# A change to a kernel

A Trainium2 kernel in raw Bass for eight cores. Each change is traced through the code before it is run; then its result is given, and at the end why.

## The inputs

From the reference program:

~~~python
D_MODEL = 1024
BATCH = 32
SEQ = 256
DEPTH = 1
DEC_BATCH = 8
DEC_SEQ = 1024
PAST_LEN = 256
GRID_W = 64
N_HEADS = 8
N_KV_HEADS = 2
HEAD_DIM = 64
GROUP = N_HEADS // N_KV_HEADS
ATTN_W = N_HEADS * HEAD_DIM
KV_W = N_KV_HEADS * HEAD_DIM
WINDOW = 128
ATTN_SCALE = HEAD_DIM ** -0.5
ROPE_BASE = 10000.0
ROPE_PAIRS_AXIS = HEAD_DIM // 4
D_RNN = 512
N_RNN_BLOCKS = 8
RNN_BLOCK = D_RNN // N_RNN_BLOCKS
CONV_W = 4
CONV_LEFT = 2
RG_C = 8.0
D_MIX = ATTN_W + D_RNN
D_IN = ATTN_W + 2 * KV_W + 2 * D_RNN
N_MOD = 6
PEER_HEADS = 8
N_KEYS = 128
N_EXPERTS = N_KEYS * N_KEYS
PEER_DQ = 256
PEER_TOPK = 16
PEER_BLOCK = 128
EPS = 1e-6
def setup_inputs(seed: int = 0) -> dict:
    key = jax.random.key(seed)
    ks = jax.random.split(key, 32)
    f32 = jnp.float32
    nrm = lambda k, shape, s: jax.random.normal(k, shape, f32) * s
    a0 = jax.random.uniform(ks[13], (DEPTH, 2, D_RNN), f32, 0.9, 0.999)
    sig = a0 ** (1.0 / RG_C)
    rg_lambda = jnp.log(sig) - jnp.log1p(-sig)
    return {
        "x_prompt": nrm(ks[0], (BATCH, SEQ, D_MODEL), 1.0),
        "x_sample": nrm(ks[1], (DEC_BATCH, DEC_SEQ, D_MODEL), 1.0),
        "cache_k": nrm(ks[2], (DEC_BATCH, DEPTH, PAST_LEN, N_KV_HEADS, HEAD_DIM), 1.0),
        "cache_v": nrm(ks[3], (DEC_BATCH, DEPTH, PAST_LEN, N_KV_HEADS, HEAD_DIM), 1.0),
        "state_rnn": nrm(ks[4], (DEC_BATCH, DEPTH, 2, D_RNN), 0.5),
        "c": nrm(ks[5], (DEC_BATCH, D_MODEL), 1.0),
        "c_ctx": nrm(ks[6], (D_MODEL,), 1.0),
        "w_mod": nrm(ks[7], (DEPTH, D_MODEL, N_MOD * D_MODEL), 0.5 * D_MODEL ** -0.5),
        "b_mod": nrm(ks[8], (DEPTH, N_MOD * D_MODEL), 0.02),
        "g_norm_mix": 1.0 + nrm(ks[9], (DEPTH, D_MODEL), 0.1),
        "g_norm_ffn": 1.0 + nrm(ks[10], (DEPTH, D_MODEL), 0.1),
        "w_in": nrm(ks[11], (DEPTH, D_MODEL, D_IN), D_MODEL ** -0.5),
        "conv_w": nrm(ks[12], (DEPTH, CONV_W, D_RNN), CONV_W ** -0.5),
        "conv_b": nrm(ks[14], (DEPTH, D_RNN), 0.02),
        "rg_w_a": nrm(ks[15], (DEPTH, 2, N_RNN_BLOCKS, RNN_BLOCK, RNN_BLOCK), RNN_BLOCK ** -0.5),
        "rg_b_a": nrm(ks[16], (DEPTH, 2, D_RNN), 0.02),
        "rg_w_i": nrm(ks[17], (DEPTH, 2, N_RNN_BLOCKS, RNN_BLOCK, RNN_BLOCK), RNN_BLOCK ** -0.5),
        "rg_b_i": nrm(ks[18], (DEPTH, 2, D_RNN), 0.02),
        "rg_lambda": rg_lambda,
        "attn_sink": nrm(ks[19], (DEPTH, N_HEADS), 0.5),
        "w_out": nrm(ks[20], (DEPTH, D_MIX, D_MODEL), D_MIX ** -0.5),
        "peer_w_query": nrm(ks[21], (DEPTH, D_MODEL, PEER_HEADS, PEER_DQ), D_MODEL ** -0.5),
        "peer_sub_keys": nrm(ks[22], (DEPTH, PEER_HEADS, 2, N_KEYS, PEER_DQ // 2), (PEER_DQ // 2) ** -0.5),
        "peer_u": nrm(ks[23], (DEPTH, N_EXPERTS, D_MODEL), D_MODEL ** -0.5),
        "peer_v": nrm(ks[24], (DEPTH, N_EXPERTS, D_MODEL), PEER_HEADS ** -0.5),
        "g_final": 1.0 + nrm(ks[25], (D_MODEL,), 0.1),
    }
~~~

## The kernel

This version passes the check below. Parts that the changes do not touch are left out, as marked.

~~~python
import numpy as np
from contextlib import ExitStack
import concourse.bass as bass
import concourse.mybir as mybir
from concourse.bass_utils import run_bass_kernel_spmd
F32 = mybir.dt.float32
BF16 = mybir.dt.bfloat16
I32 = mybir.dt.int32
U32 = mybir.dt.uint32
AF = mybir.ActivationFunctionType
ALU = mybir.AluOpType
AX = mybir.AxisListType
NCORES = 8
D = 1024
KC = 8
# ... lines 16 to 22 left out
NEXP = 16384
NG = 4
TPG = 4
TG = TPG * 128
NBLK = 128
GC = 8
NCH = NBLK // GC
LAG = 1
AT_NORM = lambda k: 2 + 6 * k
AT_QUERY = lambda c: 28 + 4 * c
# ... lines 33 to 39 stand in the diff
    def __init__(self, nc, es, at, final):
        self.nc, self.es, self.at, self.final = nc, es, at, final
        self.sem = {}
        self.count = {}
        self.passed = {}
    def _get(self, name):
        if name not in self.sem:
            self.sem[name] = self.es.enter_context(self.nc.semaphore("s_" + name))
            self.count[name] = 0
        return self.sem[name]
    def then_inc(self, inst, name, key=None, by=1):
        inst.then_inc(self._get(name), by)
        self.count[name] += by
        self.at[(name, key)] = self.count[name]
    def wait_ge(self, eng, name, key=None):
        value = self.at[(name, key)] if self.final else self.at.get((name, key), 1)
        if self.passed.get((eng.engine, name), 0) < value:
            eng.wait_ge(self._get(name), value)
            self.passed[(eng.engine, name)] = value
# ... lines 59 to 71 left out
def emit(at, final):
    nc = bass.Bass("TRN2", target_bir_lowering=False)
    def din(name, shape, dt=F32):
        return nc.dram_tensor(name, list(shape), dt, kind="ExternalInput").ap()
    def dout(name, shape, dt=F32):
        return nc.dram_tensor(name, list(shape), dt, kind="ExternalOutput").ap()
# ... lines 78 to 110 left out
    wq16_d = nc.dram_tensor("wq16_scr", [2048, D], BF16, kind="Internal").ap()
    gate_d = nc.dram_tensor("gate_scr", [NG, 16, 128, 128 * 32], BF16, kind="Internal").ap()
    mods_d = nc.dram_tensor("mods_scr", [2, 6144], F32, kind="Internal").ap()
    x1_d = nc.dram_tensor("x1_scr", [2048, D], F32, kind="Internal").ap()
    pe, act, dve, pool, sp = nc.tensor, nc.scalar, nc.vector, nc.gpsimd, nc.sync
    with ExitStack() as es:
        S = Sems(nc, es, at, final)
        def ps(stack, name, shape, dt=F32):
            return stack.enter_context(nc.psum_tensor("pp_" + name, list(shape), dt))
        def sb(stack, name, shape, dt=F32):
            return stack.enter_context(nc.sbuf_tensor("sb_" + name, list(shape), dt))
# ... lines 122 to 130 left out
        sinkT = sb(es, "sinkT", [128, 8])
        esink = sb(es, "esink", [128, 8])
        stT = sb(es, "stT", [128, 8])
        rgs = sb(es, "rgs", [128, 24])
        hb = sb(es, "hb", [128, 16])
        rgtmp = sb(es, "rgtmp", [128, 8])
        Gb = sb(es, "Gb", [128, D])
        SHb = sb(es, "SHb", [128, D])
        GAb = sb(es, "GAb", [128, D])
# ... lines 140 to 151 stand in the diff
            S.then_inc(sp.dma_start(out=fvec[:], in_=fv_d), "c_fvec", by=16)
            S.then_inc(sp.dma_start(out=sinkT[:], in_=sink_d), "c_sink", by=16)
            S.then_inc(sp.dma_start(out=stT[:], in_=stT_d), "c_st", by=16)
            S.then_inc(sp.dma_start(out=cT[:], in_=cT_d), "c_cT", by=16)
            S.then_inc(sp.dma_start(out=bmod2[:], in_=bmod_d.to_broadcast([2, 6144])), "c_bmod", by=16)
            wmod_v = wmod_d.rearrange("(kc p) n -> p kc n", p=128)
            def load_wm(nb):
                if nb >= 4:
                    S.wait_ge(sp, "mods_mm", nb - 4)
                for hf in range(2):
                    S.then_inc(sp.dma_start(out=wm[nb % 4][:, hf * 4:(hf + 1) * 4, :],
                                      in_=wmod_v[:, hf * 4:(hf + 1) * 4, nb * 512:(nb + 1) * 512]),
                         f"wm{nb % 4}", nb, by=16)
            for nb in range(3):
                load_wm(nb)
# ... lines 167 to 173 stand in the diff
                S.then_inc(sp.dma_start(out=mods_d[:, nb * 512:(nb + 1) * 512], in_=mrow[nb % 2][:]),
                     f"mods_out{nb % 2}", nb, by=16)
        def act_mods():
            S.wait_ge(act, "c_sink")
            S.then_inc(act.activation(out=esink[:], in_=sinkT[:], func=AF.Exp), "act_const", "esink")
            S.wait_ge(act, "c_fvec")
            S.then_inc(act.activation(out=rgtmp[:], in_=fvec[:, 36:44], func=AF.Exp, scale=-1.0), "act_const", "exp")
            S.wait_ge(act, "act_const", "exp")
            S.then_inc(act.activation(out=rgtmp[:], in_=rgtmp[:], func=AF.Ln, bias=1.0, scale=1.0), "act_const", "softplus")
            S.wait_ge(act, "c_cT")
            S.then_inc(act.activation(out=sgT[:], in_=cT[:], func=AF.Sigmoid), "act_const", "sgT")
        def dve_mods():
# ... lines 186 to 188 left out
            for nb in range(12):
                S.wait_ge(dve, "mods_mm", nb)
                if nb >= 2:
                    S.wait_ge(dve, f"mods_out{nb % 2}", nb - 2)
                S.then_inc(dve.tensor_tensor(out=mrow[nb % 2][:], in0=psP[nb % 2][0:2, :],
                                       in1=bmod2[:, nb * 512:(nb + 1) * 512], op=ALU.add), "mods_row", nb)
        def pe_mods():
            S.wait_ge(pe, "dve_const", "sT")
            for nb in range(12):
                S.wait_ge(pe, f"wm{nb % 4}", nb)
                if nb >= 2:
                    S.wait_ge(pe, "mods_row", nb - 2)
                for kc in range(KC):
                    mm = pe.matmul(psP[nb % 2][0:2, :], lhsT=sT[:, 2 * kc:2 * kc + 2], rhs=wm[nb % 4][:, kc, :],
                                   start=(kc == 0), stop=(kc == KC - 1))
                S.then_inc(mm, "mods_mm", nb)
        def mods_over(eng):
            S.wait_ge(eng, "mods_out0", 10)
            S.wait_ge(eng, "mods_out1", 11)
        def sp_load_mods(which, stage, ga=True, pro=True):
            base = 0 if stage == "A" else 3 * D
            gsrc = gmix_d if stage == "A" else gffn_d
            def row(off):
                return mods_d[which:which + 1, base + off:base + off + D].to_broadcast([128, D])
            if ga:
                S.then_inc(sp.dma_start(out=GAb[:], in_=row(2 * D)), "m_ga", (stage, which), by=16)
            if pro:
                S.then_inc(sp.dma_start(out=SHb[:], in_=row(0)), "m_sh", (stage, which), by=16)
                S.then_inc(sp.dma_start(out=Gb[:], in_=row(D)), "m_g", (stage, which), by=16)
                S.then_inc(sp.dma_start(out=gtmp[:], in_=gsrc.to_broadcast([128, D])), "m_gt", (stage, which), by=16)
# ... lines 219 to 224 left out
        hm = sb(esA, "hm", [128, KC, 1024], BF16)
# ... lines 226 to 231 left out
        PT = [sb(esA, f"PT{i}", [128, 5, 512], BF16) for i in range(2)]
        xr = sb(esA, "xr", [128, 4, 1036])
        gy = sb(esA, "gy", [128, 4, 1024], BF16)
# ... lines 235 to 243 left out
        w_in = sb(esA, "w_in", [128, KC, D_IN], BF16)
        w_out = sb(esA, "w_out", [128, KC, D], BF16)
        rgw = sb(esA, "rgw", [128, 16, 128])
        wsw = sb(esA, "wsw", [128, KC, 640], BF16)
# ... lines 248 to 259 left out
        xo = [v for buf in (qT, gy) for v in [buf[:].bitcast(F32).rearrange("p a b -> p (a b)")[:, i * D:(i + 1) * D] for i in range(2)]]
        xo += [buf[:, i, :] for buf in (rg_t, rg_g) for i in range(2)]
# ... lines 262 to 264 left out
        def pool_mixer():
            S.then_inc(pool.dma_start(out=identb[:], in_=ident_d), "c_identb", by=16)
            S.wait_ge(pool, "mods_mm", 8)
            win_v = win_d.rearrange("(kc p) n -> p kc n", p=128)
            for kc in range(KC):
                S.then_inc(pool.dma_start(out=w_in[:, kc, :], in_=win_v[:, kc, :]), "w_in", by=16)
            mods_over(pool)
# ... lines 272 to 274 left out
            wsw_v = wsw_d.rearrange("(kc p) n -> p kc n", p=128)
            for kc in range(0, KC, 4):
                S.then_inc(pool.dma_start(out=wsw[:, kc:kc + 4, :], in_=wsw_v[:, kc:kc + 4, :]), "wsw", by=16)
            wout_v = wout_d.rearrange("(kc p) n -> p kc n", p=128)
            for kc in range(KC):
                S.then_inc(pool.dma_start(out=w_out[:, kc, :], in_=wout_v[:, kc, :]), "w_out", by=16)
            S.then_inc(pool.dma_start(out=mask2[:], in_=mask_d.rearrange("p (a b) -> p a b", a=2)), "c_mask", by=16)
            S.then_inc(pool.dma_start(out=ckT[:], in_=ckT_d), "c_ckT", by=16)
            cv_v = cv_d.rearrange("(kt p) (k d) -> p kt k d", p=128, k=2)
            S.wait_ge(pool, "filled", "cvz")
            for kvh in range(2):
                S.then_inc(pool.dma_start(out=cvz[:, :, kvh, 0:64], in_=cv_v[:, :, kvh, :]), "c_cvz", by=16)
# ... lines 287 to 299 stand in the diff
            S.then_inc(pool.dma_start(out=uv16_d[rows, i % 2 * D:(i % 2 + 1) * D], in_=src[rows, :]), f"conv{i // 4}", by=16)
        def load_x(s, tl):
            r = s * 8 + tl
            if r >= NXT:
                S.wait_ge(sp, "xn", ((r - NXT) // 8, (r - NXT) % 8))
            src = xs_d if s else xp_d
# ... lines 306 to 312 stand in the diff
            S.then_inc(sp.dma_start(out=cosT[:], in_=cos_d), "c_cos", by=16)
            S.then_inc(sp.dma_start(out=sinT[:], in_=sin_d), "c_sin", by=16)
            sp_load_mods(0, "A", pro=False)
            for s in range(2):
                if s == 0:
                    for t in range(8):
                        S.wait_ge(sp, "kv", (0, t))
                        S.then_inc(sp.dma_start(out=nk_d[t * 128:(t + 1) * 128, :], in_=kvf[t % 4][:, 0:128]), f"o_kv{t % 4}", ("k", t), by=16)
                        S.then_inc(sp.dma_start(out=nv_d[t * 128:(t + 1) * 128, :], in_=kvf[t % 4][:, 128:256]), f"o_kv{t % 4}", ("v", t), by=16)
                    S.wait_ge(sp, "dve_mod", ("A", 0))
                    S.wait_ge(sp, "xn", (0, 7))
                    sp_load_mods(1, "A", ga=False)
# ... lines 325 to 341 left out
                if s == 0:
                    sp_load_mods(1, "A", pro=False)
# ... lines 344 to 346 left out
        def units(s):
            u = [("xr", nb, ch) for nb in range(2) for ch in range(4)]
            u += [("gy", nb, ch) for nb in range(2) for ch in range(4)]
            for nb in range(2):
                for p in range(5):
                    u += [("q", nb, p)] + ([("qs", nb, p)] if s else [])
# ... lines 353 to 358 left out
        def wait_unit(eng, s, unit):
            what, i, j = unit
            if what == "v":
                S.wait_ge(eng, "kv", (s, i))
            elif what in ("q", "qs"):
                S.wait_ge(eng, "qk", (s, unit))
            else:
                S.wait_ge(eng, what, (s, i, j))
        def main_items(s):
            return [u for u in units(s) if u[0] not in ("xr", "qs")] + [("att", it, 0) for it in range(16)]
        AT_RG = lambda ch: 4 + 9 * ch
        def slots_of(s, b):
            if s == 0:
                return [(i, b // 2 * 2 + i, False) for i in range(2)]
            return [(i, b - 1 + i, False) for i in (0, 2, 1) if 0 <= b - 1 + i < 8] + [(3, 0, True), (4, 1, True)]
# ... lines 374 to 380 stand in the diff
                pe_out(s)
        def pe_unit(s, x):
            what, i, j = units(s)[x]
            if x >= 2:
                wait_unit(pe, s, units(s)[x - 2])
            elif s == 1:
                S.wait_ge(pe, "o_mul", (0, 6, x))
            bank = psP[x % 2]
            if what == "v":
                c0 = 512 if s == 0 else 640
                for kc in range(KC):
                    mm = pe.matmul(bank[:, 0:768 - c0], lhsT=hm[:, kc, i * 128:(i + 1) * 128], rhs=w_in[:, kc, c0:768],
                                   start=(kc == 0), stop=(kc == KC - 1))
            else:
                w = wsw if what == "qs" else w_in
                c0 = {"xr": 768, "gy": 1280, "q": 0, "qs": 0}[what] + j * 128
                for kc in range(KC):
                    mm = pe.matmul(bank[:], lhsT=w[:, kc, c0:c0 + 128], rhs=hm[:, kc, i * 512:(i + 1) * 512],
                                   start=(kc == 0), stop=(kc == KC - 1))
            S.then_inc(mm, "pj", (s, x))
        def pe_scores(s, it):
            b, kvh = it // 2, it % 2
            rows = slice(kvh * 64, kvh * 64 + 64)
            for sl in slots_of(s, b):
                n = score_list(s).index((it, sl))
# ... lines 406 to 409 left out
                S.then_inc(pe.matmul(psS_A[n % 3][:], lhsT=keys[rows, kt * 128:(kt + 1) * 128], rhs=qT[rows, :, b * 128:(b + 1) * 128],
                                     start=True, stop=True), "sc", (s, n))
        def pe_values(s, it):
            b, kvh = it // 2, it % 2
            sls = slots_of(s, b)
            S.wait_ge(pe, "p_exp", (s, score_list(s).index((it, sls[-1]))))
            if s == 1:
                S.wait_ge(pe, "p_mask", it)
            if it >= 2:
                S.wait_ge(pe, "att_o", (s, it - 2))
            for p in range(4):
                for n, (place, kt, cached) in enumerate(sls):
                    vals = cvz if cached else vz
                    mm = pe.matmul(psP[it % 2][:, p * 65:(p + 1) * 65], lhsT=PT[it % 2][:, place, p * 128:(p + 1) * 128],
                                   rhs=vals[:, kt, kvh, :], start=(n == 0), stop=(n == len(sls) - 1))
            S.then_inc(mm, "pv", (s, it))
        def pe_turn(s, b):
# ... lines 427 to 429 left out
            elif s == 1:
# ... lines 431 to 434 left out
        def pe_front(s):
            def turn_in(tl):
                S.wait_ge(pe, "xn", (s, tl))
                if tl >= 2:
                    S.wait_ge(pe, "hm", (s, tl - 2))
                for kc in range(KC):
                    tp = pe.transpose(psSb[tl % 2][:, kc * 128:(kc + 1) * 128], xn[tl % 2][:, kc * 128:(kc + 1) * 128], identb[:])
# ... lines 442 to 445 left out
            S.wait_ge(pe, "hm", (s, 3))
# ... lines 447 to 449 left out
            S.wait_ge(pe, "hm", (s, 7))
# ... lines 451 to 482 left out
        def pe_rg(s):
            for ch in range(4):
                for k, (d, gate) in enumerate([(0, 0), (0, 1), (1, 0), (1, 1)]):
                    yield AT_RG(ch) + k - 1
                    S.wait_ge(pe, "xc", (s, ch))
                    for half in range(2):
                        if k > 0 or ch > 0:
                            S.wait_ge(pe, "rg_tanh", (s, ch, k - 1, half) if k > 0 else (s, ch - 1, 3, half))
                        elif s == 1:
# ... lines 492 to 496 left out
        def pe_out(s):
# ... lines 498 to 500 left out
            for tl in range(8):
                for half in range(2):
                    if tl >= 2:
                        S.wait_ge(pe, "o_mul", (s, tl - 2, half))
                    for mc in range(KC):
                        mix = hm[:, mc, tl * 128:(tl + 1) * 128] if mc < 4 else rnn16[:, mc - 4, tl * 128:(tl + 1) * 128]
                        mm = pe.matmul(out_bank(tl, half)[:], lhsT=mix, rhs=w_out[:, mc, half * 512:(half + 1) * 512],
                                       start=(mc == 0), stop=(mc == KC - 1))
                    S.then_inc(mm, "omm", (s, tl, half))
            if s == 0:
                S.wait_ge(pe, "c_ident")
                S.wait_ge(pe, "rnn", (3, 1))
                S.then_inc(pe.transpose(psT[0:32, 0:128], rnn_o[:].rearrange("p a b c -> p (a b c)"), ident[:]), "rnn_tp")
        def act_stats(xt, st, name, key):
            ss, rt, _ = st
            S.then_inc(act.activation(out=junk_act[:], in_=xt[:], func=AF.Square, accum_out=ss[:]), name + "_ss", key)
# ... lines 517 to 523 stand in the diff
            what, i, j = units(s)[x]
            bank = psP[x % 2]
            S.wait_ge(act, "pj", (s, x))
            cols = slice(i * 512, (i + 1) * 512)
            if what == "xr":
                S.wait_ge(act, *(("xr_pad",) if s else ("filled", "xr")))
                if s == 0:
                    dst, src = xr_seq[:, j, 2 * i:2 * i + 2, 2:258], bank[:].rearrange("p (s t) -> p s t", s=2)
                else:
                    dst, src = xr[:, j, 2 + i * 512:514 + i * 512], bank[:]
                S.then_inc(act.activation(out=dst, in_=src, func=AF.Copy), "xr", (s, i, j))
            elif what == "gy":
                if s == 1:
                    residual_over(act, 0, (2, 3))
                S.then_inc(act.activation(out=gy[:, j, cols], in_=bank[:], func=AF.Gelu_apprx_tanh), "gy", (s, i, j))
            elif what == "q":
                S.then_inc(act.activation(out=kT[:, cols] if j == 4 else qT[:, j, cols], in_=bank[:], func=AF.Copy), "qk", (s, ("q", i, j)))
            elif what == "v":
# ... lines 542 to 547 left out
                S.then_inc(act.activation(out=vz[:, i, :, 0:64], in_=v.rearrange("p (k d) -> p k d", k=2), func=AF.Copy), "kv", (s, i))
        def act_front(s):
            def stats(tl):
                r = s * 8 + tl
                S.wait_ge(act, f"xt{r % NXT}", r)
                if tl >= 2:
                    S.wait_ge(act, "st_rs", (s, tl - 2))
                act_stats(xt[r % NXT], st[tl % 2], "st", (s, tl))
            def hm_copy(tl):
                S.wait_ge(act, "tp", (s, tl))
                S.then_inc(act.activation(out=hm[:, :, tl * 128:(tl + 1) * 128],
# ... lines 559 to 567 stand in the diff
                act_unit(s, x)
                hm_copy(4 + x)
            for x in range(4, 8):
                act_unit(s, x)
            if s == 1:
                S.wait_ge(act, "rnn_tp")
                S.then_inc(act.activation(out=rnn_t[:], in_=psT[0:32, 0:128], func=AF.Copy), "rnn_t")
            rg = Side(act_rg(s))
            for t, item in enumerate(main_items(s)):
                what, i, j = item
                if what == "att":
                    for sl in slots_of(s, i // 2):
                        n = score_list(s).index((i, sl))
                        S.wait_ge(act, "sc", (s, n))
                        if i >= 2:
                            S.wait_ge(act, "pv", (s, i - 2))
# ... lines 584 to 587 left out
                elif not (s == 1 and what == "q"):
# ... lines 589 to 592 left out
        def act_turned(s, b):
            S.wait_ge(act, "ot_tp", (s, b))
            S.then_inc(act.activation(out=hm[:, 0:4, b * 128:(b + 1) * 128],
                                      in_=psTb[:, 0:512].rearrange("p (c t) -> p c t", c=4), func=AF.Copy), "att_h", (s, b))
        def act_rg(s):
            S.wait_ge(act, "dve_const", "hb")
            for ch in range(4):
                for k, (d, gate) in enumerate([(0, 0), (0, 1), (1, 0), (1, 1)]):
# ... lines 601 to 605 left out
                    elif s == 1:
# ... lines 607 to 612 left out
                                                  bias=hb[:, gate * 8 + fi:gate * 8 + fi + 1]), "rg_tanh", (s, ch, k, half))
                    if gate == 1:
                        S.wait_ge(act, "rg_tanh", (s, ch, k - 1, 1))
                        S.then_inc(act.activation(out=rg_t[:, d, :], in_=rg_a[:, d, :], func=AF.Exp, scale=rgs[:, 8 + fi:9 + fi],
                                                  bias=rgs[:, 16 + fi:17 + fi]), "rg_exp", (s, ch, d, 0))
                        S.wait_ge(act, "rg_exp", (s, ch, d, 0))
                        S.then_inc(act.activation(out=rg_a[:, d, :], in_=rg_a[:, d, :], func=AF.Exp, scale=rgs[:, fi:fi + 1],
                                                  bias=rgs[:, fi:fi + 1]), "rg_exp", (s, ch, d, 1))
                yield AT_RG(ch) + 5
# ... lines 622 to 628 stand in the diff
            S.then_inc(dve.tensor_scalar(out=rgs[:, 16:24], in0=rgtmp[:], scalar1=-8.0, scalar2=LN_QUARTER, op0=ALU.mult, op1=ALU.add),
                       "dve_const", "rgsq")
            S.wait_ge(dve, "c_fvec")
            S.then_inc(dve.tensor_scalar(out=hb[:], in0=fvec[:, 20:36], scalar1=0.5, scalar2=None, op0=ALU.mult), "dve_const", "hb")
            for s in range(2):
                dve_front(s)
                dve_out(s)
        def dve_front(s):
            if s == 1:
# ... lines 638 to 640 left out
            dve_load_mods(s, "A")
            S.wait_ge(dve, "m_sh", ("A", s))
            S.wait_ge(dve, "dve_mod", ("A", s))
            for tl in range(8):
# ... lines 645 to 650 left out
                S.then_inc(dve.scalar_tensor_tensor(out=x[:], in0=x[:], scalar=rstd[:, 0:1], in1=Gb[:], op0=ALU.mult, op1=ALU.mult),
                           "xn", ("gain", s, tl))
                S.wait_ge(dve, "xn", ("gain", s, tl))
                if tl >= 2:
                    S.wait_ge(dve, "tp", (s, tl - 2))
                elif s == 1:
                    S.wait_ge(dve, "tp", (0, 6 + tl))
                S.then_inc(dve.tensor_tensor(out=xn[tl % 2][:], in0=x[:], in1=SHb[:], op=ALU.add), "xn", (s, tl))
            if s == 1:
# ... lines 660 to 665 stand in the diff
                what, i, j = item
                if what == "att":
                    if i == 0:
                        dve_mask(s, 0)
                    if i < 15:
                        dve_mask(s, i + 1)
                    dve_att(s, i)
                elif s == 1 and what == "q":
                    x = units(s).index(item)
# ... lines 675 to 678 left out
                    else:
                        S.wait_ge(dve, "pv", (0, 15))
                        residual_over(dve, 0, (0, 1))
                    S.wait_ge(dve, "pj", (s, x))
                    S.then_inc(dve.tensor_tensor(out=rt1[:], in0=psP[x % 2][:], in1=cosT[:, cols], op=ALU.mult), "qk", (s, ("q", i, j)))
                    S.wait_ge(dve, "pj", (s, x + 1))
                    S.then_inc(dve.tensor_tensor(out=rt2[:], in0=psP[(x + 1) % 2][:], in1=sinT[:, cols], op=ALU.mult), "qk", (s, ("qs", i, j)))
                    S.wait_ge(dve, "qk", (s, ("qs", i, j)))
# ... lines 687 to 689 left out
        def dve_mask(s, it):
            if s == 0:
                return
            edge = [sl for sl in slots_of(s, it // 2) if sl[0] in (0, 2)]
            for sl in edge:
                S.wait_ge(dve, "p_exp", (s, score_list(s).index((it, sl))))
                pt = PT[it % 2][:, sl[0], :].rearrange("p (h q) -> p h q", h=4)
                m = dve.tensor_tensor(out=pt, in0=pt, in1=mask2[:, sl[0] // 2, :].unsqueeze(1).to_broadcast([128, 4, 128]), op=ALU.mult)
            S.then_inc(m, "p_mask", it)
        def dve_att(s, it):
            b, kvh = it // 2, it % 2
            S.wait_ge(dve, "act_const", "esink")
            S.wait_ge(dve, "pv", (s, it))
            o = psP[it % 2][:, 0:260].rearrange("p (h x) -> p h x", h=4)
            if it > 0 or s > 0:
                S.wait_ge(dve, "att_o", (s, it - 1) if it > 0 else (0, 15))
            S.then_inc(dve.tensor_tensor(out=den[:], in0=o[:, :, 64], in1=esink[:, kvh * 4:kvh * 4 + 4], op=ALU.add), "den", ("sum", s, it))
            S.wait_ge(dve, "den", ("sum", s, it))
            S.then_inc(dve.reciprocal(out=den[:], in_=den[:]), "den", ("rec", s, it))
            S.wait_ge(dve, "den", ("rec", s, it))
            if b >= 2:
                S.wait_ge(dve, "ot_tp", (s, b - 2))
            elif s == 1:
                S.wait_ge(dve, "ot_tp", (0, 6 + b))
            S.then_inc(dve.tensor_tensor(out=ob[b % 2][:, kvh * 256:(kvh + 1) * 256].rearrange("p (h x) -> p h x", h=4), in0=o[:, :, 0:64],
                                         in1=den[:].unsqueeze(2).to_broadcast([128, 4, 64]), op=ALU.mult), "att_o", (s, it))
        def dve_rg(s):
            S.wait_ge(dve, "c_st")
            for ch in range(4):
# ... lines 719 to 723 left out
                elif s == 1:
# ... lines 725 to 766 left out
                S.wait_ge(dve, "gy", (s, 1, 3))
                if s == 1:
                    S.wait_ge(dve, "omm", (0, 7, 1))
                S.then_inc(dve.tensor_tensor(out=rnn16[:, ch, 0:1024], in0=rg_g[:, 0, :], in1=gy[:, ch, :], op=ALU.mult), "rg_out", (s, ch))
        def dve_out(s):
            S.wait_ge(dve, "m_ga", ("A", s))
# ... lines 773 to 792 left out
        h2T = [sb(esB, f"h2T{i}", [128, KC, TG], BF16) for i in range(2)]
        U = [sb(esB, f"U{i}", [128, KC, 128], BF16) for i in range(4)]
        V = [sb(esB, f"V{i}", [128, GC, 512], BF16) for i in range(3)]
        Wc = [sb(esB, f"Wc{i}", [128, 16, GC, 32], BF16) for i in range(2)]
        gl = [sb(esB, f"gl{i}", [128, 2, TG], BF16) for i in range(2)]
        P = [sb(esB, f"P{i}", [128, GC, TG], BF16) for i in range(2)]
# ... lines 799 to 802 left out
        wq = [sb(esB, f"wq{i}", [128, KC, 128], BF16) for i in range(2)]
# ... lines 804 to 829 left out
        Wst = [sb(esB, f"Wst{i}", [128, 128, 32], BF16) for i in range(2)]
# ... lines 831 to 834 left out
        psR = ps(es, "psR", [128, 512])
        psS = ps(es, "psS", [128, 512])
        psRb = psR[:].bitcast(BF16)
# ... lines 838 to 850 left out
        def passes(block, route, final):
            first = [Side(r) for r in route(0)]
            for h in range(2 * NBLK):
                for r in first:
                    r.run(h)
            for r in first:
                r.run(1 << 30)
            ahead = []
            behind = None
            for n in range(N_ALL + GC):
                g, blk = n // NBLK, n % NBLK
                if blk == 0:
                    for r in ahead:
                        r.run(1 << 30)
                    ahead = [Side(r) for r in route(g + 1)] if g + 1 < NG else []
                    behind = Side(final(g - 1)) if g > 0 else None
                for half in range(2):
                    block(n, half)
                    if behind:
                        behind.run(2 * blk + half)
                    for r in ahead:
                        r.run(2 * blk + half)
            if behind:
                behind.run(1 << 30)
        def x1_tile(g, k):
            return x1t[:] if g else acc[:, k, :]
        def sp_experts():
            mixer_over(sp)
            S.then_inc(sp.dma_start(out=GFb[:], in_=gfin_d.to_broadcast([128, D])), "c_gfb", by=16)
            sp_load_mods(0, "B")
            def load_u(n):
                if n >= 4:
                    S.wait_ge(sp, "umm", n - 4)
                b = n % NBLK
                S.wait_ge(sp, f"conv{b // 16}")
                S.then_inc(sp.dma_start(out=U[n % 4][:], in_=uv16_d[b * 128:(b + 1) * 128, 0:D].rearrange("p (k e) -> p k e", k=KC)),
# ... lines 887 to 892 stand in the diff
                r = (ch % NCH) * GC * 128
                S.wait_ge(sp, f"conv{ch % NCH // 2}")
                S.then_inc(sp.dma_start(out=V[i][:], in_=uv16_d[r:r + GC * 128, D + half * 512:D + (half + 1) * 512]
                                        .rearrange("(b j) d -> j b d", j=128)), f"V{i}", (ch, half), by=16)
            def load_w(ch):
                g = ch // NCH
                if ch >= 2:
                    S.wait_ge(sp, "pm", (ch - 2) * GC + GC - 1)
                for i in range(2):
                    S.wait_ge(sp, f"o_W{i}", (g, 14 + i))
# ... lines 903 to 912 stand in the diff
            for n in range(NG * NBLK):
                if n + 3 < NG * NBLK:
                    load_u(n + 3)
                ch = n // GC
                if n % GC == 1:
                    load_v(ch, 0)
                if n % GC == 5:
                    load_v(ch, 1)
                if n % GC == (6 if (ch + 1) % NCH == 0 else 2) and ch + 1 < NG * NCH:
# ... lines 922 to 931 stand in the diff
            yield 0
            if g == 2:
                S.wait_ge(pool, "h2b", (1, TPG - 1))
                S.wait_ge(pool, "dve_mod", ("B", 0))
                row = mods_d[1:2, 3 * D:6 * D]
                S.then_inc(pool.dma_start(out=SHb[:], in_=row[:, 0:D].to_broadcast([128, D])), "m_sh2", by=16)
                S.then_inc(pool.dma_start(out=Gb[:], in_=row[:, D:2 * D].to_broadcast([128, D])), "m_g2", by=16)
            for k in range(TPG):
                yield max(0, AT_NORM(k) - 3)
                t = g * TPG + k
                if g > 0 and k > 0:
                    S.wait_ge(pool, "h2b", (g, k - 1))
                elif g > 0:
                    S.wait_ge(pool, "h2b", (g - 1, TPG - 1))
                S.then_inc(pool.dma_start(out=x1_tile(g, k), in_=x1_d[t * 128:(t + 1) * 128, :]), f"x1t{k}", g, by=16)
            if g == 0:
# ... lines 948 to 962 stand in the diff
                t = g * TPG + k
                if t > 0:
                    S.wait_ge(pool, "yt", ("add", (t - 1) // TPG, (t - 1) % TPG))
                S.then_inc(pool.dma_start(out=xf[:], in_=x1_d[t * 128:(t + 1) * 128, :]), "xf", (g, k), by=16)
                yield AT_FINAL(k) + 3
                S.wait_ge(pool, "yt", (g, k))
                dst = ys_d[(t - NTP) * 128:(t - NTP + 1) * 128, :] if t >= NTP else yp_d[t * 128:(t + 1) * 128, :]
                S.then_inc(pool.dma_start(out=dst, in_=yt[:]), "o_y", (g, k), by=16)
                if g == 1 and k == TPG - 1:
                    S.wait_ge(pool, "yt", ("ga", g, k))
# ... lines 973 to 979 stand in the diff
                t = g * TPG + k
                S.wait_ge(pe, "c_identb")
                S.wait_ge(pe, "h2b", (g, k))
                if k > 0:
                    S.wait_ge(pe, "h2T", (g, k - 1))
                elif g > 0:
                    S.wait_ge(pe, "ijgT", (g - 1, TPG - 1))
                for kc in range(KC):
                    tp = pe.transpose(psRb[:, kc * 128:(kc + 1) * 128], h2b[t % 2][:, kc * 128:(kc + 1) * 128], identb[:])
# ... lines 989 to 1000 stand in the diff
                query(c)
                yield AT_QUERY(c) + 3
                S.wait_ge(pe, "qc", (g, c))
                if c > 0:
                    S.wait_ge(pe, "scs", (g, c - 1))
                elif g > 0:
                    S.wait_ge(pe, "scs", (g - 1, 15))
                for k in range(TPG):
                    mm = pe.matmul(psS[:, k * 128:(k + 1) * 128], lhsT=qc[c % 2][:, k * 128:(k + 1) * 128], rhs=skT[:, c, :],
                                   start=True, stop=True)
                S.then_inc(mm, "smm", (g, c))
        def pe_hot(g):
            for k in range(TPG):
                yield AT_HOT(k, 0)
# ... lines 1015 to 1019 left out
                for i in range(3):
                    tp = pe.transpose(psR[:, i * 128:(i + 1) * 128], ijg[k % 2][:, i, :], ident[:])
                S.then_inc(tp, "ijgtp", (g, k))
                for b in range(32):
                    yield AT_HOT(k, b // 2) + 3
                    w = (g * TPG + k) * 32 + b
                    S.wait_ge(pe, "hot", (g, k, b // 2))
                    if w >= 2:
                        S.wait_ge(pe, "wev", ((w - 2) // 128, (w - 2) // 32 % TPG, (w - 2) % 32))
                    for tt in range(4):
                        mm = pe.matmul(psW[w % 2][:, tt * 128:(tt + 1) * 128], lhsT=hotB[w // 2 % 2][:, w % 2, :, tt],
                                       rhs=hotA[w // 2 % 2][:, w % 2, :, tt], start=True, stop=True)
                    S.then_inc(mm, "wmm", (g, k, b))
# ... lines 1033 to 1037 left out
        def pe_first(n):
# ... lines 1039 to 1042 left out
            S.wait_ge(pe, "h2T", (g, TPG - 1))
            if n >= 2:
                S.wait_ge(pe, "gelu", n - 2)
            for kc in range(KC):
                mm = pe.matmul(psU[n % 2][:], lhsT=U[n % 4][:, kc, :], rhs=h2T[g % 2][:, kc, :],
                               start=(kc == 0), stop=(kc == KC - 1))
            S.then_inc(mm, "umm", n)
        def pe_second(n):
# ... lines 1051 to 1055 left out
            S.wait_ge(pe, f"V{(2 * ch + cols) % 3}", (ch, cols))
            if piece(n - 2):
                S.wait_ge(pe, "vev", n - 2)
            for b in range(GC):
                mm = pe.matmul(psV[n % 2][:], lhsT=P[ch % 2][:, b, k * 128:(k + 1) * 128], rhs=V[(2 * ch + cols) % 3][:, b, :],
                               start=(b == 0), stop=(b == GC - 1))
            S.then_inc(mm, "vmm", n)
        def pe_experts():
            mixer_over(pe)
            passes(pe_block, lambda g: [pe_route(g), pe_hot(g)], lambda g: iter(()))
        def act_route(g):
            for k in range(TPG):
# ... lines 1068 to 1076 left out
                S.then_inc(act.activation(out=h2T[g % 2][:, :, k * 128:(k + 1) * 128],
                                          in_=psRb.rearrange("p (k t) -> p k t", k=KC), func=AF.Copy), "h2T", (g, k))
            for c in range(16):
                yield AT_QUERY(c) + 1
                S.wait_ge(act, "qmm", (g, c))
                if c >= 2:
                    S.wait_ge(act, "smm", (g, c - 2))
                elif g > 0:
                    S.wait_ge(act, "smm", (g - 1, 14 + c))
                S.then_inc(act.activation(out=qc[c % 2][:], in_=psR[:], func=AF.Copy), "qc", (g, c))
# ... lines 1087 to 1090 left out
                elif g > 0:
# ... lines 1092 to 1117 left out
        def act_hot(g, k):
            yield AT_HOT(k, 0)
            S.wait_ge(act, "ijgtp", (g, k))
            if g * TPG + k > 0:
                S.wait_ge(act, "hot", (g, k - 1, 15) if k > 0 else (g - 1, TPG - 1, 15))
            S.then_inc(act.activation(out=ijgT[:], in_=psR[:, 0:384].rearrange("p (i t) -> p i t", i=3), func=AF.Copy),
                       "ijgT", (g, k))
            for b in range(32):
                yield AT_HOT(k, b // 2) + 3
                w = (g * TPG + k) * 32 + b
                S.wait_ge(act, "wmm", (g, k, b))
                q = w // 8
                if q >= 2:
                    S.wait_ge(act, f"o_W{q % 2}", ((q - 2) // 16, (q - 2) % 16))
# ... lines 1132 to 1137 stand in the diff
                if n >= 4:
                    S.wait_ge(act, "pm", n // 2 * 2 - 3)
                S.then_inc(act.activation(out=gl[n // 2 % 2][:, n % 2, :], in_=psU[n % 2][:], func=AF.Gelu_apprx_tanh), "gelu", n)
        def act_final(g):
            for k in range(TPG):
                yield AT_FINAL(k) + 1
                S.wait_ge(act, "yt", ("add", g, k))
                if g * TPG + k > 0:
                    S.wait_ge(act, "sF_rs", (g, k - 1) if k > 0 else (g - 1, TPG - 1))
                act_stats(yt, stF, "sF", (g, k))
        def act_experts():
            mixer_over(act)
            passes(act_block, lambda g: [act_route(g), act_hots(g)], act_final)
# ... lines 1151 to 1206 left out
        def dve_top(g, k):
# ... lines 1208 to 1211 left out
            elif g > 0:
# ... lines 1213 to 1298 left out
        def dve_hot(g, k):
            for b in range(16):
                yield AT_HOT(k, b) + 1
# ... lines 1302 to 1313 left out
        def dve_block(n, half):
            if half == 0 and n < NG * NBLK and n % 2 == 1:
# ... lines 1316 to 1320 left out
                S.then_inc(dve.tensor_tensor(out=P[ch % 2][:, b - 1:b + 1, :].rearrange("p b (s t) -> p b s t", s=16),
# ... lines 1322 to 1324 left out
            if half == 1 and piece(n):
# ... lines 1326 to 1328 left out
                if ch % NCH == 0:
                    if ch > 0:
                        S.wait_ge(dve, "yt", ("ga", ch // NCH - 1, k))
# ... lines 1332 to 1335 left out
        def dve_final(g):
            for k in range(TPG):
# ... lines 1338 to 1346 left out
                S.then_inc(dve.tensor_tensor(out=yt[:], in0=acc[:, k, :], in1=GAb[:], op=ALU.mult), "yt", ("ga", g, k))
                S.wait_ge(dve, "yt", ("ga", g, k))
# ... lines 1349 to 1356 left out
        def dve_experts():
            mixer_over(dve)
            passes(dve_block, lambda g: [dve_route(g), dve_hots(g)], dve_final)
# ... lines 1360 to 1385 left out
def _consts():
# ... lines 1387 to 1399 left out
    U = (ki <= qi).astype(np.float32)
# ... lines 1401 to 1417 left out
    for ch in range(4):
# ... lines 1419 to 1472 left out
~~~

## The check

Each version is built for the chip and then run in the instruction-level simulator with its race detector on. The run must end, and the outputs must be finite and agree with the reference within bounds. A version can fail by a data race, a semaphore race, a deadlock, NaN or inf, wrong values, a read of memory that it has not written, or a refusal by the build. The simulator fills memory that was never written with NaN and refuses most reads of bytes that still belong to an earlier tile. The race detector takes semaphore waits and drains, with what follows from them, as order. Queue order serves between TensorE's matmuls and transposes, except in the row-tile case below; on another engine it does not order a compute instruction's write after an earlier compute instruction's read, whatever the distance. It also counts as data races, when nothing orders them, two engines on one PSUM bank and 32-partition quadrant, reads included; two matmuls from different row tiles of one tiling mode into one bank and quadrant; and two Pool instructions in which different Q7 cores both read or both write the same 16 partitions, the cores being counted from each operand's start partition. A wait on an engine's compute instruction covers its earlier compute instructions. Most reads of SBUF or PSUM bytes last written under another tensor's name are refused, padding included.

## Change 1, to the kernel above

~~~diff
--- before.py
+++ after.py
@@ -33,7 +33,9 @@
 AT_TOP = lambda k, step: (97, 114, 150, 186)[k] + (step if k == 0 else 2 * step)
 AT_HOT = lambda k, b: (115, 151, 187, 223)[k] + (b * 36 // 16 if k < 3 else b * 19 // 16)
 AT_FINAL = lambda k: 7 + 4 * k
-LATE_CONV = 8
+ROUTE_CONV = 12
+PASS_CONV = 4
+AT_CONV = lambda i: 30 + 40 * i
 NXT = 3
 LN_QUARTER = -2 * 0.6931471805599453
 class Sems:
@@ -140,12 +142,12 @@
         gtmp = sb(es, "gtmp", [128, D])
         junk_act = sb(es, "junk_act", [128, D], BF16)
         es0 = ExitStack()
+        wm = [sb(es0, f"wm{i}", [128, KC, 512]) for i in range(4)]
+        bmod2 = sb(es0, "bmod2", [2, 6144])
+        mrow = [sb(es0, f"rows{i}", [2, 512]) for i in range(2)]
         cT = sb(es0, "cT", [128, 16])
         sgT = sb(es0, "sgT", [128, 16])
         sT = sb(es0, "sT", [128, 16])
-        bmod2 = sb(es0, "bmod2", [2, 6144])
-        wm = [sb(es0, f"wm{i}", [128, KC, 512]) for i in range(4)]
-        mrow = [sb(es0, f"rows{i}", [2, 512]) for i in range(2)]
         es0.close()
         def sp_mods():
             S.then_inc(sp.dma_start(out=ident[:], in_=ident_d), "c_ident", by=16)
@@ -167,7 +169,10 @@
             for nb in range(12):
                 if nb + 3 < 12:
                     load_wm(nb + 3)
-                if nb == 9:
+                if nb == 6:
+                    S.wait_ge(sp, "mods_out0", 2)
+                    S.wait_ge(sp, "mods_out1", 3)
+                    sp_load_mods(0, "A", ga=False)
                     for tl in range(NXT):
                         load_x(0, tl)
                 S.wait_ge(sp, "mods_row", nb)
@@ -287,13 +292,13 @@
             for i in range(2):
                 S.then_inc(pool.dma_start(out=wq16_d[i * 1024:(i + 1) * 1024, :], in_=wq_d[i * 1024:(i + 1) * 1024, :]),
                            "wq_conv", by=16)
-            for i in range(32 - LATE_CONV):
+            for i in range(32 - ROUTE_CONV - PASS_CONV):
                 S.wait_ge(pool, *CONV_AT[i])
                 convert(i)
         CONV_AT = []
         for s in range(2):
-            CONV_AT += [("hm", (s, 7)), ("gy", (s, 1, 0)), ("qk", (s, ("q", 0, 1))), ("qk", (s, ("q", 0, 4))), ("qk", (s, ("q", 1, 3))),
-                        ("kv", (s, 3))] + [("pv", (s, it)) for it in (0, 2, 5, 8, 11, 14)]
+            CONV_AT += [("gy", (s, 1, 0)), ("qk", (s, ("q", 0, 1))), ("qk", (s, ("q", 0, 4))), ("qk", (s, ("q", 1, 3))), ("kv", (s, 3))]
+            CONV_AT += [("pv", (s, it)) for it in (0, 3, 6)]
         def convert(i):
             rows = slice(i // 2 * 1024, (i // 2 + 1) * 1024)
             src = (pu_d, pv_d)[i % 2]
@@ -306,7 +311,6 @@
             S.then_inc(sp.dma_start(out=xt[r % NXT][:], in_=src[tl * 128:(tl + 1) * 128, :]), f"xt{r % NXT}", r, by=16)
         def sp_mixer():
             mods_over(sp)
-            sp_load_mods(0, "A", ga=False)
             S.then_inc(sp.dma_start(out=rgw[:], in_=rgw_d.rearrange("p (a b) -> p a b", a=16)), "c_rgw", by=16)
             for tl in range(NXT, 8):
                 load_x(0, tl)
@@ -374,7 +378,7 @@
         def score_list(s):
             return [(it, sl) for it in range(16) for sl in slots_of(s, it // 2)]
         def pe_mixer():
-            mods_over(pe)
+            S.wait_ge(pe, "mods_row", 11)
             S.wait_ge(pe, "c_identb")
             for s in range(2):
                 pe_front(s)
@@ -517,7 +521,6 @@
             S.wait_ge(act, name + "_ss", key)
             S.then_inc(act.activation(out=rt[:], in_=ss[:], func=AF.Sqrt, scale=1.0 / D, bias=EPS), name + "_rt", key)
         def act_mixer():
-            mods_over(act)
             for s in range(2):
                 act_front(s)
         def act_unit(s, x):
@@ -559,9 +562,11 @@
                                           in_=psSb[tl % 2].rearrange("p (k t) -> p k t", k=KC), func=AF.Copy), "hm", (s, tl))
             stats(0)
             stats(1)
+            S.wait_ge(act, "mods_mm", 11)
             for tl in range(4):
                 stats(tl + 2)
                 hm_copy(tl)
+            mods_over(act)
             for x in range(4):
                 if x < 2:
                     stats(x + 6)
@@ -622,7 +627,6 @@
                 S.wait_ge(act, "rg_b", ("min", s, ch))
                 S.then_inc(act.activation(out=rg_t[:], in_=rg_t[:], func=AF.Sqrt, scale=-1.0, bias=0.25), "rg_sqrt", (s, ch))
         def dve_mixer():
-            mods_over(dve)
             S.wait_ge(dve, "act_const", "softplus")
             S.then_inc(dve.tensor_scalar(out=rgs[:, 0:8], in0=rgtmp[:], scalar1=-4.0, scalar2=None, op0=ALU.mult), "dve_const", "rgs4")
             S.then_inc(dve.tensor_scalar(out=rgs[:, 8:16], in0=rgtmp[:], scalar1=-8.0, scalar2=None, op0=ALU.mult), "dve_const", "rgs8")
@@ -660,6 +664,7 @@
                 S.wait_ge(dve, "c_cos")
                 S.wait_ge(dve, "c_sin")
                 S.wait_ge(dve, "c_mask")
+            mods_over(dve)
             rg = Side(dve_rg(s))
             rg.run(-1)
             for t, item in enumerate(main_items(s)):
@@ -887,6 +892,8 @@
                            f"U{n % 4}", n, by=16)
             def load_v(ch, half):
                 i = (2 * ch + half) % 3
+                if 2 * ch + half < 3:
+                    S.wait_ge(sp, "qmm", (0, 15))
                 if 2 * ch + half >= 3:
                     p = 2 * ch + half - 3
                     S.wait_ge(sp, "vmm", last_piece(p // 2, p % 2))
@@ -903,10 +910,11 @@
                 S.then_inc(sp.dma_start(out=Wc[ch % 2][:].rearrange("p s i t -> p s (i t)"),
                                         in_=gate_d[g, :, :, (ch % NCH) * 256:(ch % NCH) * 256 + 256].rearrange("s j x -> j s x")),
                            f"Wc{ch % 2}", ch, by=16)
+            S.wait_ge(sp, "wq_conv")
+            for i in range(4):
+                S.then_inc(sp.dma_start(out=wq0_buf(i), in_=wq16_d[i * 512:(i + 1) * 512, :].rearrange("(j p) x -> p j x", p=128)),
+                           "wq0all", i, by=16)
             wq_at = {AT_QUERY(c) // 2 - 3: c for c in range(16)}
-            S.wait_ge(sp, "wq_conv")
-            for c in range(16):
-                load_wq(0, c)
             for n in range(3):
                 load_u(n)
             load_w(0)
@@ -922,10 +930,16 @@
                     load_w(ch + 1)
                 if n // NBLK + 1 < NG and n % NBLK in wq_at:
                     load_wq(n // NBLK + 1, wq_at[n % NBLK])
+        def wq0_buf(i):
+            buf = V[i] if i < 3 else P[0]
+            return buf[:].rearrange("p b d -> p (b d)").rearrange("p (j x) -> p j x", j=4)
+        def wq_tile(g, c, kc):
+            return wq[c % 2][:, kc, :] if g else wq0_buf(c // 4)[:, c % 4, kc * 128:(kc + 1) * 128]
         def load_wq(g, c):
-            if g * 16 + c >= 2:
-                p = g * 16 + c - 2
-                S.wait_ge(sp, "qmm", (p // 16, p % 16))
+            if c >= 2:
+                S.wait_ge(sp, "qmm", (g, c - 2))
+            elif g > 1:
+                S.wait_ge(sp, "qmm", (g - 1, 14 + c))
             S.then_inc(sp.dma_start(out=wq[c % 2][:], in_=wq16_d[c * 128:(c + 1) * 128, :].rearrange("p (k e) -> p k e", k=KC)),
                        f"wq{c % 2}", (g, c), by=16)
         def pool_route(g):
@@ -948,15 +962,13 @@
                 S.then_inc(pool.dma_start(out=skT[:], in_=skT_d.rearrange("p (a b) -> p a b", a=16)), "c_skT", by=16)
                 S.then_inc(pool.dma_start(out=iota16[:], in_=iota_d.rearrange("p (j x) -> p j x", j=16)), "c_iota", by=16)
                 S.then_inc(pool.dma_start(out=iota128[:], in_=iotab_d.rearrange("p (i t) -> p i t", t=4)), "c_iotab", by=16)
-                for i in range(32 - LATE_CONV, 32):
+                S.wait_ge(pool, "wq0all", 3)
+                for i in range(32 - ROUTE_CONV - PASS_CONV, 32 - PASS_CONV):
                     convert(i)
-        def pool_hot(g):
-            for w in range(16):
-                k, q = w // 4, w % 4
-                yield AT_HOT(k, q * 4 + 3) + 5
-                S.wait_ge(pool, "wev", (g, k, q * 8 + 7))
-                S.then_inc(pool.dma_start(out=gate_d[g, w, :, :], in_=Wst[w % 2][:].rearrange("p i t -> p (i t)")),
-                           f"o_W{w % 2}", (g, w), by=16)
+            if g == 1:
+                for i in range(PASS_CONV):
+                    yield AT_CONV(i)
+                    convert(32 - PASS_CONV + i)
         def pool_final(g):
             for k in range(TPG):
                 yield max(0, AT_FINAL(k) - 8)
@@ -973,7 +985,7 @@
                     S.then_inc(pool.dma_start(out=GAb[:], in_=mods_d[1:2, 5 * D:6 * D].to_broadcast([128, D])), "m_ga2", by=16)
         def pool_experts():
             mixer_over(pool)
-            passes(lambda n, half: None, lambda g: [pool_route(g), pool_hot(g)], pool_final)
+            passes(lambda n, half: None, lambda g: [pool_route(g)], pool_final)
         def pe_route(g):
             for k in range(TPG):
                 yield AT_NORM(k) + 7
@@ -989,12 +1001,12 @@
                 S.then_inc(tp, "h2tp", (g, k))
             S.wait_ge(pe, "c_skT")
             def query(c):
-                S.wait_ge(pe, f"wq{c % 2}", (g, c))
+                S.wait_ge(pe, *((f"wq{c % 2}", (g, c)) if g else ("wq0all", 3)))
                 S.wait_ge(pe, "h2T", (g, TPG - 1))
                 if c > 0:
                     S.wait_ge(pe, "qc", (g, c - 1))
                 for kc in range(KC):
-                    mm = pe.matmul(psR[:], lhsT=wq[c % 2][:, kc, :], rhs=h2T[g % 2][:, kc, :], start=(kc == 0), stop=(kc == KC - 1))
+                    mm = pe.matmul(psR[:], lhsT=wq_tile(g, c, kc), rhs=h2T[g % 2][:, kc, :], start=(kc == 0), stop=(kc == KC - 1))
                 S.then_inc(mm, "qmm", (g, c))
             for c in range(16):
                 yield AT_QUERY(c)
@@ -1132,6 +1144,11 @@
                 t0 = (b % 8) * 4
                 S.then_inc(act.activation(out=Wst[q % 2][:, :, t0:t0 + 4], in_=psW[w % 2][:].rearrange("p (t i) -> p i t", t=4),
                                           func=AF.Copy), "wev", (g, k, b))
+                if b % 8 == 7:
+                    w = k * 4 + b // 8
+                    S.wait_ge(act, "wev", (g, k, b))
+                    S.then_inc(act.dma_start(out=gate_d[g, w, :, :], in_=Wst[w % 2][:].rearrange("p i t -> p (i t)")),
+                               f"o_W{w % 2}", (g, w), by=16)
         def act_block(n, half):
             if half == 0 and n < NG * NBLK:
                 S.wait_ge(act, "umm", n)
~~~

### Trace

1. Hunks in order.
 - Constants: `LATE_CONV` becomes `ROUTE_CONV = 12`, `PASS_CONV = 4`, `AT_CONV`.
 - es0 order: `wm`, `bmod2`, `mrow`, then `cT`, `sgT`, `sT`.
 - `sp_mods`: at `nb == 6`, waits on `mods_out0/1`, the SHb/Gb/gtmp loads, then xt loads (was nb 9).
 - Conversions in the mixer: 16 with a new `CONV_AT`.
 - `sp_mixer`: the moved load is deleted.
 - `pe_mixer`: `mods_over` becomes `mods_row` 11.
 - `act_mixer`, `dve_mixer`: `mods_over` goes; act waits on `mods_mm` 11 before `hm_copy` and `mods_over` before units; dve waits `mods_over` before the RG part.
 - `load_v`: first three wait `qmm` (0, 15).
 - `sp_experts`: 4 loads into `V[0..2]`, `P[0]` under `wq0all`; `load_wq` waits rewritten; `wq_tile`.
 - Pool: 12 conversions after `wq0all`, 4 in route 1; `pool_hot` removed.
 - `act_hot`: issues the gate DMA itself.

2. Conversion counts. 32 - 12 - 4 = 16; `CONV_AT` gets 5 + 3 per sequence, so 16 entries, and index 15 exists. Route 0 covers 16..27 and route 1 covers 28..31. Each `conv{i // 4}` still totals 64, and its readers wait with key None, which is the last count. All keys, such as `("gy", (s, 1, 0))` and `("pv", (s, 6))`, are incremented in printed lines. This closes on arithmetic.

3. Can `conv7` hang? `load_u` at b = 112 needs conversions 28..31, which pool issues in route(1), run during group 0 at slots 30, 70, 110, 150. Before them pool waits `h2b` (1, 2) at most, work of roughly slot 20, so block 10. The sp queue needs `conv7` at n = 109 (`load_u(112)`) and at n = 113. `convert` itself waits for nothing. No cycle.

4. The early mods reads. SHb reads columns 0..1023 (nb 0, 1) and Gb reads 1024..2047 (nb 2, 3). The waits are `mods_out0` key 2 = 32 and `mods_out1` key 3 = 32. Could the DMA of nb 4, already issued, fill the count? The Trainium skill's DMA page warns of exactly that for two DMAs in flight on one semaphore. Here dve writes row nb only after `mods_out{nb % 2}` of nb - 2, and sp issues nb 4 after `mods_row` 4. So nb 2 has landed before nb 4 starts: one DMA per semaphore is in flight. Writes in flight, nb 4 and 5, touch columns 2048 and up. No hang: both DMAs were issued earlier on sp. SHb, Gb, gtmp lie in `es`, outside es0.

5. xt at nb 6 instead of 9. Where is xt? Its declaration is left out. The es0 extent is unchanged: 64 KiB + 24 KiB + 4 KiB + 192 B. In the passing version xt was loaded with only `mods_row` 8 behind it, when bmod2, wm1..3, mrow and sT were live. Of the wm tiles only old wm0 (about 24.2 to 40.2 KiB) was free, so xt either lies past es0 or by luck inside such a hole. Past es0 is much the likelier; the lines shown do not exclude the other.
 The same argument settles `w_in` (8 * 1792 * 2 = 28 KiB, loaded after `mods_mm` 8): it does not fit a 16 KiB hole, so it lies past es0 and the reorder cannot hurt it.

6. Act without `mods_over`. `hm` is the large buffer at the front of esA, 16 KiB, and now meets `wm`. Its writer waits `S.wait_ge(act, "mods_mm", 11)`; PE's reads of every wm are covered by that, and the wm DMAs were waited for by PE. bmod2 and mrow are placed at 64 to 92 KiB, where buffers such as the rg group would lie. Those are first written by act after `mods_over(act)`. Before that act's mixer part writes, besides `hm`, only `junk_act` (es) and the small statistics tiles, whose place is left out.

7. Dve without `mods_over`. It writes rgs, hb (es), Gb, then xt in place and xn. `dve_load_mods` has the m_g, m_gt loads of step 4. xn's place is left out too. The RG work starts after `mods_over(dve)`. Pool's fills still come after `mods_over(pool)`.

8. PE. It writes only PSUM. psP's last mods reader is dve's row 11, and PE waits for `mods_row` 11. Its SBUF inputs are written by others and awaited at `xn`, `hm`.

9. The wq borrow. `V[i]` has 8 * 512 = 4096 elements and `P[0]` has 8 * 512 = 4096, so both view as [128, 4, 1024]. Rows i*512 + j*128 + p give c = 4i + j, and `wq_tile` takes c // 4, c % 4 and columns kc * 128: c = 5 reads buffer 1, j = 1, rows 640..767, as before. PE waits `wq0all` key 3 = 64, the total, so partial counts cannot mislead. The DMAs follow `wq_conv` and `mixer_over(sp)`.

10. Who overwrites the borrowed tiles? `load_v` (0,0), (0,1), (1,0) each stand behind `qmm` (0, 15), the last query. P[0] is first written by dve at block 1 from `gl`, hence after gelu, which follows `umm`, which PE issues after all of route(0). A wait on a PE instruction covers its earlier ones, so the query reads are over. The exact wait is left out, but the product cannot read gl without it.

11. `load_wq` for g ≥ 1. At g = 1, c = 0, 1 wait for nothing, and `wq` has no earlier reader, since group 0 used V and P. c = 2 waits `qmm` (1, 0); g = 2, c = 0 waits `qmm` (1, 14). Each wq semaphore has one DMA in flight.

12. Gate DMA on act. With q = g*16 + k*4 + b // 8, the copies go to `Wst[q % 2]`, and the DMA reads `Wst[w % 2]`, w = k*4 + b // 8, the same parity. At b = 7, w = 0; at b = 31 of k = 3, w = 15. It waits `wev` of its own last copy first. Reuse of the slot waits `o_W` of q - 2, so one DMA per semaphore. `w` is recomputed at the loop head. ACT may issue plain DMAs (HWDGE), per the Trainium skill. sp's `load_w` still finds keys (g, 14 + i), issued near slot 243, before its use at slot 252.

13. Forecast. Counts, views, semaphores and slot reuse close. The riskiest new access is act's `hm` write over wm, closed by `mods_mm` 11; what remains is the unseen placement of xt, xn and the statistics tiles against es0. A pass is the likelier outcome, with a data race as the alternative.

Verdict before the run: it passes the check (chance of passing: 80 in 100).

### Result

The version passed the check. It also gave the right result on a Trainium2 chip.

## Why change 1 passed

A near version failed with a data race:

~~~text
RaceCondition: Single-core race (core 0)
READ(wq16_scr) without proper synchronization with prior op WRITE(wq16_scr) that updates s_wq_conv to 16, but this READ only waited on s_wq_conv >= 0. Both are SDMA packets (numbered per (queue, engine) ring, over the whole run, in the order their producers registered them): prior is packets on SWDGE queue 0 (qPoolDynamic) engines 0,1,2,3,4,5,6,7,8,9,10,11,12,13,14,15 (#23 on engine 0); current is packets on HWDGE queue of SP (qSPDynamicHW) engines 0,1,2,3,4,5,6,7,8,9,10,11,12,13,14,15 (#123 on engine 0): different DMA queues, and nothing but a waited semaphore orders packets across queues. Re [cut]
[cut]
~~~

From that version to this one:

~~~diff
--- before.py
+++ after.py
@@ -911,9 +911,9 @@
                                         in_=gate_d[g, :, :, (ch % NCH) * 256:(ch % NCH) * 256 + 256].rearrange("s j x -> j s x")),
                            f"Wc{ch % 2}", ch, by=16)
+            S.wait_ge(sp, "wq_conv")
             for i in range(4):
                 S.then_inc(sp.dma_start(out=wq0_buf(i), in_=wq16_d[i * 512:(i + 1) * 512, :].rearrange("(j p) x -> p j x", p=128)),
                            "wq0all", i, by=16)
             wq_at = {AT_QUERY(c) // 2 - 3: c for c in range(16)}
-            S.wait_ge(sp, "wq_conv")
             for n in range(3):
                 load_u(n)
~~~

The place where the near version broke is the new bulk load of the query weights. Pool writes `wq16_scr` with two DMAs, each adding 16 to `wq_conv`. SP reads that scratch from another queue with four DMAs into `wq0_buf(i)`. The line that keeps it right is `S.wait_ge(sp, "wq_conv")`, now in front of the loop; with key None it waits for the last count, 32.

In the near version the same wait stood after the four loads. Its message names that pair: a READ of `wq16_scr` on SP's queue against the Pool-queue WRITE "that updates s_wq_conv to 16", with the READ having "only waited on s_wq_conv >= 0".

The deciding rule is in the message and on the DMA skill page: DMAs on different queues are not ordered by their queues; a wait on the earlier one's full completion count before the later one is issued orders them. `mixer_over(sp)` stands earlier, but its body is left out; the message shows that it did not supply this order.

The borrowed tiles are closed on the other side. PE waits `("wq0all", 3)`, 64, before a group 0 query, and the first three `load_v` calls wait `("qmm", (0, 15))`. The early SHb and Gb loads wait for `mods_out0` and `mods_out1` at 32 each.

The trace in hindsight. Step 9 met the deciding order with "The DMAs follow `wq_conv`", though in a clause, without weighing what its absence would do; the forecast named the `hm` write instead.

Step 11 is right in "Each wq semaphore has one DMA in flight." For g = 1, c = 0 and 1 wait for nothing, c = 2 waits only `qmm` (1, 0), which follows the wq0 load through PE's wait, and g = 2, c = 0 likewise rests on `qmm` (1, 14). No count breaks, and the statement stands. 

Steps 5, 6 and 7 rest on left-out placements of xt, xn and the statistics tiles; step 10 on the unseen wait before P is written. The pass settles these for the simulator, and the right result on the chip is one run.

To carry over. When a load from DRAM scratch is moved or replaced, check that the wait on the scratch writer's full completion count still precedes the first new read on the issuing queue.
